# A change to a kernel

A Trainium2 kernel in Tile. Each change is traced through the code before it is run; then its result is given, and at the end why.

## The reference

~~~python
import math
import jax, jax.numpy as jnp
from jax import lax
import numpy as np
D_MODEL = 1024
BATCH = 1
SEQ = 1024
DEPTH = 2
N_A_LAYERS = DEPTH // 2
N_B_LAYERS = DEPTH - N_A_LAYERS
CONV_WIDTH = 31
N_HEADS = 16
N_KV_HEADS = 4
HEAD_DIM = 64
Q_PER_KV = N_HEADS // N_KV_HEADS
WINDOW = 128
BLOCK = 128
ROPE_DIM = HEAD_DIM // 4
ROPE_THETA = 500000.0
D_FF = 4 * D_MODEL
PLE_DIM = 256
DEEPNORM_ALPHA = (2 * DEPTH) ** 0.25
DEEPNORM_BETA = (8 * DEPTH) ** -0.25
LN_EPS = 1e-5
kernel_name = "yoco_conformer_swa_sink_deepnorm"
def layer_norm(x, g, b):
    xf = x.astype(jnp.float32)
    mu = jnp.mean(xf, axis=-1, keepdims=True)
    var = jnp.mean(jnp.square(xf - mu), axis=-1, keepdims=True)
    y = (xf - mu) * lax.rsqrt(var + LN_EPS)
    return (y * g.astype(jnp.float32) + b.astype(jnp.float32)).astype(x.dtype)
def rope_tables(seq_len):
    pos = jnp.arange(seq_len, dtype=jnp.float32)
    inv_freq = ROPE_THETA ** (-jnp.arange(0, ROPE_DIM, 2, dtype=jnp.float32) / ROPE_DIM)
    ang = pos[:, None] * inv_freq[None, :]
    return jnp.cos(ang)[:, None, :], jnp.sin(ang)[:, None, :]
def partial_rope(t, cos, sin):
    half = ROPE_DIM // 2
    x1 = t[..., :half].astype(jnp.float32)
    x2 = t[..., half:ROPE_DIM].astype(jnp.float32)
    rot = jnp.concatenate([x1 * cos - x2 * sin, x2 * cos + x1 * sin], axis=-1).astype(t.dtype)
    return jnp.concatenate([rot, t[..., ROPE_DIM:]], axis=-1)
def conformer_conv(x, w_in, b_in, w_dw, b_dw, ln_g, ln_b, w_out, b_out):
    h = x @ w_in + b_in
    a, gate = jnp.split(h, 2, axis=-1)
    h = a * jax.nn.sigmoid(gate)
    h = lax.conv_general_dilated(
        h, w_dw[:, None, :], window_strides=(1,), padding=[(CONV_WIDTH - 1, 0)],
        dimension_numbers=("NWC", "WIO", "NWC"), feature_group_count=D_MODEL) + b_dw
    h = jax.nn.silu(layer_norm(h, ln_g, ln_b))
    return h @ w_out + b_out
def shared_banded_kv(x, w_k, w_v, cos, sin):
    B, T, _ = x.shape
    nb = T // BLOCK
    k = partial_rope((x @ w_k).reshape(B, T, N_KV_HEADS, HEAD_DIM), cos, sin)
    v = (x @ w_v).reshape(B, T, N_KV_HEADS, HEAD_DIM)
    def band(t):
        tb = t.reshape(B, nb, BLOCK, N_KV_HEADS, HEAD_DIM)
        prev = jnp.pad(tb, ((0, 0), (1, 0), (0, 0), (0, 0), (0, 0)))[:, :-1]
        return jnp.concatenate([prev, tb], axis=2)
    return band(k), band(v)
def band_mask(nb):
    n = jnp.arange(nb)[:, None, None]
    a = jnp.arange(BLOCK)[None, :, None]
    s = jnp.arange(2 * BLOCK)[None, None, :]
    qpos = n * BLOCK + a
    kpos = (n - 1) * BLOCK + s
    rel = qpos - kpos
    return (kpos >= 0) & (rel >= 0) & (rel < WINDOW)
def swa_sink_attention(x, w_q, sinks, w_o, kk, vv, cos, sin):
    B, T, _ = x.shape
    nb = T // BLOCK
    q = partial_rope((x @ w_q).reshape(B, T, N_HEADS, HEAD_DIM), cos, sin)
    q = q.reshape(B, nb, BLOCK, N_KV_HEADS, Q_PER_KV, HEAD_DIM)
    scores = jnp.einsum("bnqkgd,bnskd->bnkgqs", q, kk,
                        preferred_element_type=jnp.float32) * (1.0 / math.sqrt(HEAD_DIM))
    mask = band_mask(nb)[None, :, None, None]
    scores = jnp.where(mask, scores, -jnp.inf)
    sink = sinks.astype(jnp.float32).reshape(1, 1, N_KV_HEADS, Q_PER_KV, 1, 1)
    lse = jnp.logaddexp(jax.nn.logsumexp(scores, axis=-1, keepdims=True), sink)
    probs = jnp.exp(scores - lse).astype(vv.dtype)
    out = jnp.einsum("bnkgqs,bnskd->bnqkgd", probs, vv)
    return out.reshape(B, T, N_HEADS * HEAD_DIM) @ w_o
def sq_relu_mlp(x, w_up, w_down):
    return jnp.square(jax.nn.relu(x @ w_up)) @ w_down
def setup_inputs(seed: int = 0) -> dict:
    key = jax.random.key(seed)
    ks = jax.random.split(key, 32)
    f32 = jnp.float32
    def nrm(k, shape, scale):
        return jax.random.normal(k, shape, f32) * scale
    def gain(k, shape):
        return 1.0 + 0.02 * jax.random.normal(k, shape, f32)
    D = D_MODEL
    HD = N_HEADS * HEAD_DIM
    KVD = N_KV_HEADS * HEAD_DIM
    return {
        "x": nrm(ks[0], (BATCH, SEQ, D), 1.0),
        "p": nrm(ks[1], (DEPTH, BATCH, SEQ, PLE_DIM), 1.0),
        "conv_w_in": nrm(ks[2], (N_A_LAYERS, D, 2 * D), D ** -0.5),
        "conv_b_in": nrm(ks[3], (N_A_LAYERS, 2 * D), 0.02),
        "conv_w_dw": nrm(ks[4], (N_A_LAYERS, CONV_WIDTH, D), CONV_WIDTH ** -0.5),
        "conv_b_dw": nrm(ks[5], (N_A_LAYERS, D), 0.02),
        "conv_ln_g": gain(ks[6], (N_A_LAYERS, D)),
        "conv_ln_b": nrm(ks[7], (N_A_LAYERS, D), 0.02),
        "conv_w_out": nrm(ks[8], (N_A_LAYERS, D, D), D ** -0.5 * DEEPNORM_BETA),
        "conv_b_out": nrm(ks[9], (N_A_LAYERS, D), 0.02),
        "kv_w_k": nrm(ks[10], (D, KVD), D ** -0.5),
        "kv_w_v": nrm(ks[11], (D, KVD), D ** -0.5),
        "attn_w_q": nrm(ks[12], (N_B_LAYERS, D, HD), D ** -0.5),
        "attn_sinks": nrm(ks[13], (N_B_LAYERS, N_HEADS), 0.5),
        "attn_w_o": nrm(ks[14], (N_B_LAYERS, HD, D), HD ** -0.5 * DEEPNORM_BETA),
        "mix_ln_g": gain(ks[15], (DEPTH, D)),
        "mix_ln_b": nrm(ks[16], (DEPTH, D), 0.02),
        "mlp_w_up": nrm(ks[17], (DEPTH, D, D_FF), D ** -0.5),
        "mlp_w_down": nrm(ks[18], (DEPTH, D_FF, D), D_FF ** -0.5 * DEEPNORM_BETA),
        "mlp_ln_g": gain(ks[19], (DEPTH, D)),
        "mlp_ln_b": nrm(ks[20], (DEPTH, D), 0.02),
        "ple_w_proj": nrm(ks[21], (DEPTH, PLE_DIM, D), PLE_DIM ** -0.5),
        "ple_w_gate": nrm(ks[22], (DEPTH, D, D), D ** -0.5),
    }
def reference(x, p, conv_w_in, conv_b_in, conv_w_dw, conv_b_dw, conv_ln_g, conv_ln_b,
              conv_w_out, conv_b_out, kv_w_k, kv_w_v, attn_w_q, attn_sinks, attn_w_o,
              mix_ln_g, mix_ln_b, mlp_w_up, mlp_w_down, mlp_ln_g, mlp_ln_b,
              ple_w_proj, ple_w_gate):
    T = x.shape[1]
    cos, sin = rope_tables(T)
    kk = vv = None
    for i in range(DEPTH):
        if i < N_A_LAYERS:
            y = conformer_conv(x, conv_w_in[i], conv_b_in[i], conv_w_dw[i], conv_b_dw[i],
                               conv_ln_g[i], conv_ln_b[i], conv_w_out[i], conv_b_out[i])
        else:
            if i == N_A_LAYERS:
                kk, vv = shared_banded_kv(x, kv_w_k, kv_w_v, cos, sin)
            j = i - N_A_LAYERS
            y = swa_sink_attention(x, attn_w_q[j], attn_sinks[j], attn_w_o[j], kk, vv, cos, sin)
        x = layer_norm(DEEPNORM_ALPHA * x + y, mix_ln_g[i], mix_ln_b[i])
        x = layer_norm(DEEPNORM_ALPHA * x + sq_relu_mlp(x, mlp_w_up[i], mlp_w_down[i]),
                       mlp_ln_g[i], mlp_ln_b[i])
        x = x + (p[i] @ ple_w_proj[i]) * jax.nn.sigmoid(x @ ple_w_gate[i])
    return x
_drawn_inputs = setup_inputs
def setup_inputs(seed=0):
    import zlib
    import numpy as np
    out = dict(_drawn_inputs(seed))
    spreads = {}
    factors = {'conv_b_in': 8.0,
     'conv_b_dw': 7.799,
     'conv_ln_g': 8.0,
     'conv_ln_b': 8.0,
     'conv_b_out': 4.578,
     'attn_sinks': 8.0}
    for name, (base, spread) in spreads.items():
        noise = np.random.default_rng([zlib.crc32(name.encode()), seed]).standard_normal(out[name].shape)
        drawn = base * np.exp(spread * noise) if base else spread * noise
        out[name] = __import__('jax').numpy.asarray(drawn.astype(out[name].dtype))
    for name, factor in factors.items():
        out[name] = (out[name] * factor).astype(out[name].dtype)
    return out
~~~

## The kernel

This version passes the check below. Parts that the changes do not touch are left out, as marked.

~~~python
import contextlib
import numpy as np
import concourse.bacc as _bacc
import concourse.bass as bass
import concourse.tile as tile
from concourse import mybir
from concourse.bass_utils import run_bass_kernel_spmd as _run
F32 = mybir.dt.float32
F32R = mybir.dt.float32r
AF = mybir.ActivationFunctionType
ALU = mybir.AluOpType
AXIS = mybir.AxisListType.X
P = 128
T = 1024
D = 1024
KB = D // P
NT = T // P
HT = 512
# ... lines 19 to 21 left out
ROPE = 16
# ... lines 23 to 25 left out
NFF = 4 * D // P
# ... lines 27 to 32 left out
EC = SHIFTS * P
# ... lines 34 to 42 left out
PLAIN = 2
# ... lines 44 to 46 left out
GATE_GROUPS = (
    (((0, 1, 2, 3), (4, 5, 6, 7)), ((0, 1, 2, 3), (4, 5, 6, 7))),
    (((0, 1, 2, 3), (4, 5, 6, 7)), ((0, 1, 2, 3), (4, 5), (6,), (7,))),
)
PAIRS = ((0, 1), (2, 3), (4, 5), (6, 7))
MIX_GROUPS = (
    (((0, 1, 2, 3), (4, 5, 6, 7)), PAIRS), (PAIRS, PAIRS),
# ... lines 54 to 60 stand in the diff
GATE_PLAIN = (0, 1, 2, 3), (0, 1, 2, 3)
MADE = (5, 6)
GATE_TAG = "t"
# ... lines 64 to 72 stand in the diff
URGENT = 200
PLAN = (
    {
        0: [("query", 0, 0, (1,))], 1: [("query", 0, 1, (1,))], 2: [("query", 0, 2, (1,))],
        3: [("query", 1, 0, (0,))], 4: [("query", 1, 1, (0,))], 5: [("query", 1, 2, (0,))],
        6: [("load",)], 7: [("query", 1, 0, (1,))],
    },
# ... lines 80 to 85 left out
LANDING = dict(scr=4000.0, qd=5000.0, kd=5000.0, ad=5500.0, zd=6500.0, wsum=5000.0, proj=4500.0, xsp=4000.0, hid=4500.0, gpart=4500.0)
# ... lines 87 to 101 left out
def _np_rearrange(a, pat, kw):
# ... lines 103 to 106 left out
    for g, n in zip(left, a.shape):
# ... lines 108 to 118 left out
    a = a.reshape(shape).transpose([names.index(k) for g in right for k in g])
    return a.reshape([int(np.prod([size[k] for k in g])) for g in right])
class Buf:
    def __init__(self, tag, shape, dtype, space):
# ... lines 123 to 126 left out
        self.end = 0.0
        self.cells = {}
class View:
# ... lines 130 to 134 left out
    def __getitem__(self, k):
        if not isinstance(k, tuple):
            k = (k,)
        p = self.parts
        if isinstance(k[0], slice):
# ... lines 140 to 180 left out
class Recorder:
    def __init__(self):
        self.ops = []
# ... lines 184 to 191 left out
    def slots(self, tag, names):
        self.tags[tag] = dict(free=[(0.0, n) for n in names], queue=[])
# ... lines 194 to 197 left out
        o.deps, o.outs, o.bufs, o.left, o.ready, o.end = {}, [], {}, 0, 0.0, 0.0
# ... lines 199 to 203 left out
    def tile(self, tag, shape, dtype=F32, space="SB"):
        b = Buf(tag, list(shape), dtype, space)
        o = self._op("alloc", "alloc", (), {})
        o.alloc = b
        b.maker = o
        return View(b, np.arange(int(np.prod(shape[1:]))).reshape(shape[1:]), shape[0])
# ... lines 210 to 245 left out
    def later(self, by):
        self.offset += by
        yield
        self.offset -= by
# ... lines 250 to 281 left out
    def schedule(self):
# ... lines 283 to 305 left out
        order = []
# ... lines 307 to 446 left out
class Emit:
# ... lines 448 to 456 left out
    def sb(self, tag, dt=F32, n=HT):
        return self.nc.tile(tag, (P, n), dt)
# ... lines 459 to 467 left out
    def prep(self, ap, blocks=None, gate=None):
        nc = self.nc
        raw = nc.tile("raw", (P, 1024), F32)
        wh = nc.tile("wh", (P, 1024), F32R)
        wl = nc.tile("wl", (P, 1024), F32R)
        if blocks:
            for j, kb in enumerate(blocks):
                cs = slice(j * 256, (j + 1) * 256)
# ... lines 476 to 508 left out
    def transpose4(self, srcs, slack=0.0):
# ... lines 510 to 517 left out
    def spot(self, q, t):
        sl = (slice(None), slice(4 * q, 4 * q + 4), slice(t * P, (t + 1) * P))
        return self.xTh[sl], self.xTl[sl]
# ... lines 521 to 528 left out
    def row_forms(self, xt, t):
        nc = self.nc
        tt, sub, add = nc.vector.tensor_tensor, ALU.subtract, ALU.add
# ... lines 532 to 548 left out
        s3 = self.sb("z")
        tt(out=s3, in0=r[0], in1=p0, op=sub)
        s2 = self.sb("z")
        tt(out=s2, in0=p1, in1=s3, op=sub)
# ... lines 553 to 555 left out
        tt(out=r[0], in0=s2, in1=r[0], op=add)
# ... lines 557 to 559 left out
        tt(out=r[1], in0=r[1], in1=s2, op=sub)
# ... lines 561 to 563 left out
        for n, at in ((3, t), (4, t - 4)):
# ... lines 565 to 603 left out
    def tok_group(self, tiles, us, last=False):
        pss = [self.ps() for t in tiles]
        for u, (wh, wl) in enumerate(us):
# ... lines 607 to 632 left out
    def load_xT(self, h, kb, queue):
        raw = self.xraw[kb, h] = self.sb("XA"[h])
# ... lines 635 to 637 left out
    def differences(self, k):
        tt = self.nc.vector.tensor_tensor
        b11, b12, b21, b22 = (self.xraw[kb, h] for kb in (k, k + 4) for h in range(2))
        tt(out=b12, in0=b12, in1=b11, op=ALU.subtract)
        tt(out=b22, in0=b22, in1=b12, op=ALU.subtract)
        tt(out=b11, in0=b22, in1=b11, op=ALU.subtract)
        tt(out=b21, in0=b21, in1=b22, op=ALU.subtract)
# ... lines 645 to 650 left out
            hi = self.sb("B", F32R)
# ... lines 652 to 655 left out
    def conv(self):
# ... lines 657 to 679 left out
                both = self.sb("zz", F32R, 2 * HT)
# ... lines 681 to 689 left out
        def conv_in(c):
            us = ws.get(2)
            for h in (0, 1) if c == 0 else (1, 0):
                pp = [self.ps() for s in range(2)]
                def part(s, kb):
                    wh, wl = us[kb // 4]
                    o = (kb % 4) * 256 + (1 - s) * P
                    tr = [(wh[:, o : o + P], wl[:, o : o + P], *self.xs(kb, h * HT, HT))]
                    self.mm3(pp[s], tr, kb == 0, kb == KB - 1)
# ... lines 699 to 718 left out
        def conv_seven(c):
            B = {
# ... lines 721 to 726 left out
            def part(ps, tag):
                v = self.sb(tag)
                nc.scalar.activation(v, ps, AF.Identity, bias=ba[:, c : c + 1], scale=1.0)
                return v
# ... lines 731 to 769 left out
        def taps(c):
            for jj in range(2):
                pss = [self.ps() for k in range(2)]
                for j in range(2):
# ... lines 774 to 781 left out
                    for k in range(2):
                        e = self.sb("E", F32R, EC)
                        if c == 7 or (c, jj) == (6, 1):
                            raw = self.sb("B", n=EC // 2)
                        elif k:
                            raw = spread[:, j * EC // 2 : (j + 1) * EC // 2]
                        else:
                            raw = self.sb("bo", n=EC // 2)
# ... lines 790 to 802 left out
                y = self.sb("A")
# ... lines 804 to 836 left out
        def reload(q, cols):
            for h in range(2):
                for f in range(PH):
                    k = h * PH + f
                    at = slice(q * HT + cols.start, q * HT + cols.stop)
# ... lines 842 to 879 left out
        last = None
# ... lines 881 to 884 left out
        ready = 4 * (PLAIN - 1)
        made = 0
        for n in range(32 + LAG):
# ... lines 888 to 902 left out
            if n == 30 + LAG:
                last = nc.ops[-1]
# ... lines 905 to 921 left out
        for h in range(2):
            conv_ln(h)
            done.append(self.xTl.buf.last)
        self.x = []
        for t in range(NT):
            xt = self.pair("BE"[t // 4])
            for q in range(2):
                with nc.after((last, done[0])[t // 4]):
# ... lines 930 to 936 left out
    def embed(self, i, cols, tag, tiles=None):
        for k in self.embed_tiles(i, cols, tag, tiles):
            pass
    def embed_tiles(self, i, cols, tag, tiles=None):
# ... lines 941 to 944 left out
        for n, (q, w) in enumerate(zip(cols, wk)):
            for t in tiles[n] if tiles else range(NT):
                ps = self.ps()
                tr = []
                for kb in range(2):
                    tk = slice(t * P, (t + 1) * P)
                    cs = slice(kb * HT, (kb + 1) * HT)
                    tr.append((pk[kb][0][:, tk], pk[kb][1][:, tk], w[0][:, cs], w[1][:, cs]))
# ... lines 953 to 960 left out
    def mix_out(self, i, w, gb, gate):
# ... lines 962 to 964 left out
        for cc in range(2):
            us = ws.get(4)
            for g in MIX_GROUPS[i][cc]:
                pss = self.tok_group(g, us, last=g is MIX_GROUPS[i][cc][-1])
                for ps, t in zip(pss, g):
# ... lines 970 to 973 left out
    def square(self, src, tag="t"):
# ... lines 975 to 977 left out
        sq = r if src.buf.space == bass.MemoryType.PSUM else src
        nc.scalar.activation(sq, r, AF.Square)
        return sq
    def store(self, i, f, what, src):
        o = f % 4 // 2 * HT
        self.nc.sync.dma_start(self.hid[i][f // 4, what][:, o : o + HT], src)
    def keep(self, i, f, c, new=True):
        nc = self.nc
        sub, add = ALU.subtract, ALU.add
        w = nc.tile("zz", (P, 1024), F32)
        s1, s2 = w[:, 0:HT], w[:, HT : 2 * HT]
        nc.vector.tensor_tensor(out=s1, in0=c[0, 1], in1=c[1, 1], op=add)
        self.store(i, f, "s1", s1)
        if new:
            self.store(i, f, (1, 1), c[1, 1])
        nc.vector.tensor_tensor(out=s2, in0=s1, in1=c[0, 0], op=sub)
        self.store(i, f, "s2", s2)
        s3, s4 = c[0, 1], c[1, 0] if not new else s1 if f >= NFF - 4 else self.sb("t")
        nc.vector.tensor_tensor(out=s3, in0=c[0, 0], in1=s3, op=sub)
        self.store(i, f, "s3", s3)
        if new:
            self.store(i, f, (0, 0), c[0, 0])
        nc.vector.tensor_tensor(out=s4, in0=c[1, 0], in1=s2, op=sub)
        self.store(i, f, "s4", s4)
        if new:
            self.store(i, f, (1, 0), c[1, 0])
    def head_forms(self, i, f):
        c = {}
        o = f % 4 // 2 * HT
        for k, tag in (((0, 1), "v"), ((1, 1), "z"), ((0, 0), "A"), ((1, 0), "z")):
            c[k] = self.sb(tag)
            self.nc.sync.dma_start(c[k], self.hid[i][0, k][:, o : o + HT])
# ... lines 1010 to 1028 stand in the diff
        b = {}
        for j, q, tag in ((0, 0, "v"), (0, 1, "A"), (1, 1, "z"), (1, 0, "z")):
            b[j, q] = self.sb(tag)
            cols = slice(k % 2 * HT, (k % 2 + 1) * HT)
            nc.sync.dma_start(b[j, q], self.d["w_gate"][1, q, 2 * j + k // 2][:, cols])
        b11, b12, b22, b21 = b.values()
        sub = ALU.subtract
        cols = slice(k * HT, (k + 1) * HT)
        nc.slack = LOADED
        hs = {}
        for n, out, x, y in ((1, b11, b12, b11), (3, b12, b22, b12), (2, b22, b22, b11), (4, b21, b21, b22)):
            nc.vector.tensor_tensor(out=out, in0=x, in1=y, op=sub)
            hs[n] = out
        for n in (3, 1, 4, 2):
# ... lines 1043 to 1045 left out
            nc.vector.tensor_tensor(out=lo, in0=hs[n], in1=hi.bitcast(F32), op=sub)
            nc.sync.dma_start(self.gpart[n, 1][:, cols], hs[n])
        nc.slack = 0.0
    def gate_plain(self, n, k):
        nc = self.nc
        q, j = ((0, 0), (0, 1), (1, 1))[n - 5]
        cols = slice(k * HT, (k + 1) * HT)
        v, hi = self.sb("A"), self.sb(GATE_TAG, F32R)
# ... lines 1054 to 1057 left out
        nc.sync.dma_start(self.gpart[n, 0][:, cols], hi.bitcast(F32))
        nc.sync.dma_start(self.gpart[n, 1][:, cols], v)
        nc.slack = 0.0
    def gate_made(self, n, u):
        nc = self.nc
        w = nc.tile("wh", (P, 1024), F32R), nc.tile("wl", (P, 1024), F32R)
        for k in range(2):
# ... lines 1065 to 1074 stand in the diff
        self.mm3(ps, [
            (wh[:, kb * P : (kb + 1) * P], wl[:, kb * P : (kb + 1) * P], *self.xs(kb, h * HT, HT)) for kb in range(KB)
        ])
        return self.square(ps)
    def pair_units(self, srcs):
        nc = self.nc
        raw, S = {}, {}
        L, R = slice(0, HT), slice(HT, 2 * HT)
        def slot(srcs, parts):
            wh = nc.tile("wh", (P, 1024), F32R)
            wl = nc.tile("wl", (P, 1024), F32R)
            for s, c in zip(srcs, parts):
                nc.scalar.copy(wh[:, c], s)
                nc.vector.tensor_tensor(out=wl[:, c], in0=s, in1=wh[:, c].bitcast(F32), op=ALU.subtract)
            return wh, wl
        def load(k):
            raw[k] = nc.tile("raw", (P, 1024), F32)
            nc.sync.dma_start(raw[k], srcs[k])
        def u0():
            load(0)
            wh = nc.tile("wh", (P, 1024), F32R)
            wl = nc.tile("wl", (P, 1024), F32R)
            nc.scalar.copy(wh, raw[0])
            nc.vector.tensor_tensor(out=wl, in0=raw[0], in1=wh.bitcast(F32), op=ALU.subtract)
            return wh, wl
        def u1():
            load(1)
            S[1], S[2] = self.sb("g"), self.sb("g")
            nc.vector.tensor_tensor(out=S[1], in0=raw[1][:, L], in1=raw[1][:, R], op=ALU.add)
            nc.vector.tensor_tensor(out=S[2], in0=S[1], in1=raw[0][:, L], op=ALU.subtract)
            return slot((S[2], S[1]), (L, R))
        def u2():
            S[3], S[4] = self.sb("g"), self.sb("g")
            nc.vector.tensor_tensor(out=S[3], in0=raw[0][:, L], in1=raw[1][:, L], op=ALU.subtract)
            nc.vector.tensor_tensor(out=S[4], in0=raw[0][:, R], in1=S[2], op=ALU.subtract)
            return slot((S[3], S[4]), (L, R))
        def u3():
            return slot((raw[1][:, R],), (L,))
        return [u0, u1, u2, u3]
    def half_product(self, u, half, B, ps=None):
        wh, wl = u
# ... lines 1116 to 1118 left out
        self.mm3(ps, [
            (wh[:, o + k * P : o + (k + 1) * P], wl[:, o + k * P : o + (k + 1) * P], *B[k]) for k in range(4)
        ], not more, True, more)
        return ps
    def token_forms(self, tags):
        nc = self.nc
        def quarter(k, h):
            return [x[:, k, h * HT : (h + 1) * HT] for x in (self.xTh, self.xTl)]
        def f(x):
            return x.bitcast(F32)
        def tt(a, b, op, out=None):
            o = self.sb("z") if out is None else out
            nc.vector.tensor_tensor(out=o, in0=a, in1=b, op=op)
            return o
        def two(tag):
            return self.pair(tag, F32R)
        forms = {j: [None] * 4 for j in range(1, 5)}
        raw = {}
        sub, add = ALU.subtract, ALU.add
        for k in range(4):
            b11, b12, b21, b22 = quarter(k, 0), quarter(k, 1), quarter(k + 4, 0), quarter(k + 4, 1)
            t1 = tt(f(b12[0]), f(b11[0]), sub)
            lo = tt(f(b12[1]), f(b11[1]), sub)
            tt(t1, lo, add, t1)
            t2 = tt(f(b22[0]), t1, sub)
            tt(t2, f(b22[1]), add, t2)
            for j, r in ((2, t2), (1, t1)):
                forms[j][k] = two(tags[j])
                self.split(r, *forms[j][k])
            raw[k] = t2
            t3 = tt(t2, f(b11[0]), sub)
            tt(t3, f(b11[1]), sub, t3)
            forms[3][k] = two(tags[3])
            self.split(t3, *forms[3][k])
            t4 = tt(f(b21[0]), t2, sub)
            tt(t4, f(b21[1]), add, t4)
            forms[4][k] = two(tags[4])
            self.split(t4, *forms[4][k])
        return forms
    def mlp(self, i):
        nc, d, ws = self.nc, self.d, self.ws
        tags, xtags = (dict(zip((2, 1, 3, 4), "XAEB")), "EB") if i == 0 else (dict(zip((2, 1, 3, 4), "XEAB")), "AB")
        first, pairs = list(range(HEAD[i])), list(range(HEAD[i], NFF, 2))
        ws.add(*[d["w_up"][i, f] for f in first])
        for f in pairs:
            ws.add(*self.pair_units([d["w_up"][i, f + k] for k in range(2)]))
        us = ws.get(len(first))
        for h in range(2):
            for f in first:
                self.store(i, f, (f % 2, h), self.up(f, h, us[f]))
        ws.done(len(first))
# ... lines 1170 to 1182 left out
        for m, f in enumerate(pairs):
# ... lines 1184 to 1199 left out
            prod(w34, 1, plain[1, 1], p)
            c12 = self.square(p, "z")
            prod(w, 0, T[4], r)
            ws.done(2)
            self.square(plus(c21, r), "z")
            with nc.later(DEFER if f == pairs[-1] else 0):
                self.keep(i, f, {(0, 0): c11, (0, 1): c12, (1, 0): c21, (1, 1): c22})
# ... lines 1207 to 1213 stand in the diff
            if m in GATE_SUMS[i]:
                self.gate_sums(GATE_SUMS[i].index(m) + i * len(GATE_SUMS[0]))
            if f == NFF - FIRST:
                ops = self.first_operands(i)
        self.x = []
# ... lines 1219 to 1225 stand in the diff
            self.down_seven(i, cs, None if n else ops, n == len(DOWN) - 1)
    def add_to(self, t, q, ps):
        xt = self.x[t][q]
        if (t, q) in self.begun:
            self.nc.vector.tensor_tensor(out=xt, in0=xt, in1=ps, op=ALU.add)
        else:
            self.begun.add((t, q))
            self.nc.scalar.copy(xt, ps)
    def form(self, src, tag=None, spot=None):
        hs = slice(0, HT), slice(HT, 2 * HT)
        if spot:
            a, h, j = spot
            rows, cols = slice(4 * a + 2 * j, 4 * a + 2 * j + 2), hs[h]
            self.split(src.rearrange("p (k t) -> p k t", k=2), self.xTh[:, rows, cols], self.xTl[:, rows, cols])
            return [(self.xTh[:, k, cols], self.xTl[:, k, cols]) for k in range(rows.start, rows.stop)]
        if tag:
            f = [self.pair(tag, F32R) for k in range(2)]
        else:
            j = self.turn % KB
            self.turn += 1
            f = [(self.xTh[:, j, c], self.xTl[:, j, c]) for c in hs]
        if isinstance(src, list) or tag:
            for k, c in enumerate(hs):
                self.split(src[k] if isinstance(src, list) else src[:, c], *f[k])
        else:
            self.split(src, self.xTh[:, j, :], self.xTl[:, j, :])
        return f
    def part(self, ps, A, B, t, start=True, stop=True, more=False):
        tk = slice(t * P, (t + 1) * P)
        self.mm3(ps, [(a[0][:, tk], a[1][:, tk], *b) for a, b in zip(A, B)], start, stop, more)
    def quarter(self, tag, ap):
# ... lines 1257 to 1345 stand in the diff
            ws.add(*[d["w_gate"][i, cc, u] for u in range(4)])
        for cc in range(2):
            us = ws.get(4)
            cs = slice(cc * HT, (cc + 1) * HT)
            for g in GATE_GROUPS[i][cc]:
                if i == 1 and cc == 1 and NT - 1 in g:
                    self.last_tile(us, cs)
                    break
                pss = self.tok_group(g, us)
                for ps, t in zip(pss, g):
                    xt = self.x[t][cc]
                    pr = self.sb("t")
                    nc.sync.dma_start(pr, self.proj[i][t][:, cs])
# ... lines 1359 to 1362 left out
                    if i == 1:
                        nc.sync.dma_start(d["out"][t * P : (t + 1) * P, cs], xt)
                    else:
                        h, f = t // PH, t % PH
                        nc.sync.dma_start(self.xsp[h][f : T // 2 : PH, cs], xt)
# ... lines 1368 to 1370 left out
    def ple_seven(self, i):
        nc, d, ws = self.nc, self.d, self.ws
        w = d["w_gate"][i]
        order = [[w[0, 0], w[0, 1]], [w[0, 2], w[0, 3]]]
        made = {n: [lambda n=n, u=u: self.gate_made(n, u) for u in range(2)] for n in range(1, 8)}
        order = [made[n] if n in MADE else [w[q, j], w[q, j + 1]] for n, q, j in ((5, 0, 0), (6, 0, 2))]
        order += [made[2], made[1], made[7] if 7 in MADE else [w[1, 2], w[1, 3]], made[3], made[4]]
        ws.add(*[u for p in order for u in p])
# ... lines 1379 to 1383 left out
        def part(ps, A, us, t, more=False, cols=slice(0, HT)):
            tr = []
            for k in range(4):
                o = k % 2 * HT
                ws_ = slice(o + cols.start, o + cols.stop)
                tr.append((*A[t][k], *[x[:, ws_] for x in us[k // 2]]))
            self.mm3(ps, tr, not more, True, more)
        def finish(t, q, src, cols=slice(0, HT)):
            n = cols.stop - cols.start
            at = slice(q * HT + cols.start, q * HT + cols.stop)
            pr = self.sb("t")[:, 0:n]
            nc.sync.dma_start(pr, self.proj[i][t][:, at])
            s = src if src.buf.space != bass.MemoryType.PSUM else self.sb("t")[:, 0:n]
# ... lines 1397 to 1400 left out
            nc.sync.dma_start(d["out"][t * P : (t + 1) * P, at], xt)
# ... lines 1402 to 1409 left out
        one = [self.ps() for t in range(4)]
        c11 = []
        for t in range(4):
            part(one[t], plain[0, 0], us, t)
            c11.append(copy(one[t], "t"))
            self.split(self.rows[t][1].rearrange("p (a b) -> p a b", a=4), *self.spot(0, t))
        ws.done(2)
        us = ws.get(2)
        for t in range(4):
            ps = self.ps()
            part(ps, plain[1, 0], us, t)
# ... lines 1421 to 1424 left out
        for t in range(4):
            part(one[t], F[2], us, t, True)
            c21.append(copy(one[t], "g"))
# ... lines 1428 to 1430 left out
        for t in range(4):
            part(one[t], F[1], us, t, True)
            c22.append(copy(one[t], "z"))
        ws.done(2)
        us = ws.get(2)
        for t in range(4):
            part(one[t], F[4], us, t, True)
            finish(t, 1, one[t])
        ws.done(2)
        us = ws.get(2)
        two = [self.ps() for t in range(5)]
        pieces = [(t, two[t], slice(0, HT)) for t in range(3)]
        pieces += [(3, two[3 + k][:, 0:256], slice(k * 256, (k + 1) * 256)) for k in range(2)]
        for t, ps, cols in pieces:
# ... lines 1445 to 1448 left out
        for t, ps, cols in pieces:
# ... lines 1450 to 1473 left out
    def part_rows(self, u, h):
        wh, wl = u
# ... lines 1476 to 1486 left out
    def keep_query_rows(self, pair, row, first, step, h):
        cols = slice(h * HT, (h + 1) * HT)
        end = first + (P - 1) * step + 1
# ... lines 1490 to 1494 left out
    def keep_key_rows(self, pair, parts, row, first, step, h):
        cols = slice(h * HT, (h + 1) * HT)
        n = parts.stop - parts.start
        end = first + (n - 1) * step + 1
# ... lines 1499 to 1505 left out
        pair = [self.sb("A", F32R) for k in range(2)]
        self.scaled_split(src, *pair)
        self.keep_query_rows(pair, row, first, step, h)
    def rope_queries(self, x1, x2, h):
        nc = self.nc
        cs, sn = (v[:, h * HT : (h + 1) * HT] for v in self.rt)
# ... lines 1512 to 1517 left out
    def keep_keys(self, k, ps, h):
        nc = self.nc
        hi, lo = (self.sb("A", F32R) for j in range(2))
# ... lines 1521 to 1525 left out
        cs, sn = (v[:, h * HT : (h + 1) * HT] for v in self.rt)
# ... lines 1527 to 1543 left out
        src = self.dram(self.qd, rows, tk, lambda a: a.rearrange("(h r) t -> r h t", r=P)[:, 4 * g : 4 * g + 4, tk], P)
# ... lines 1545 to 1550 left out
        src = self.dram(
            self.kd, (*range(5), *range(8, 13)), slice(lo, hi),
            lambda a: a.rearrange("(g r) (k t) -> r g k t", r=P, k=2)[:, g, :, lo:hi], P,
        )
# ... lines 1555 to 1569 left out
    def attention(self):
# ... lines 1571 to 1590 left out
        def rest(s, c, halves):
# ... lines 1592 to 1629 left out
        for gp in range(2):
            before = None
            for n in range(NT):
                tk = slice(n * P, (n + 1) * P)
                if gp and n % 2 == 0:
                    v = nc.tile("zz", (P, 1024), F32).rearrange("p (k t) -> p k t", k=4)
                    nc.sync.dma_start(v, self.ad.rearrange("p (k t) -> p k t", k=4)[:, :, n * P : (n + 2) * P])
                    for m in range(2):
                        to = slice((n + m) * P, (n + m + 1) * P)
# ... lines 1639 to 1676 left out
    def scores(self, n, g, q, keys):
# ... lines 1678 to 1682 left out
        for jj in range(2):
# ... lines 1684 to 1689 left out
            if n == 0:
                mask = self.mask.unsqueeze(1).to_broadcast([P, 2, P])
                nc.vector.tensor_tensor(out=dst, in0=ps[:, :, 0:P], in1=mask, op=ALU.add)
                continue
# ... lines 1694 to 1708 left out
    def values(self, s, n, gl, gp, before, vd):
        nc = self.nc
        pp = self.transpose4([s[:, h, 0:P] for h in range(4)])
        pT = [self.sb("A", F32R) for j in range(2)]
        self.split(pp, *pT)
        po = self.ps("pv")
        def v(x):
            return x[:, gl].rearrange("p s e -> p (s e)")
        tr = [(v((before or vd)[0]), p) for p in pT]
        if n:
            for p in pT:
                m = self.sb("A", F32R)
                nc.gpsimd.affine_select(
                    out=m, in_=p, pattern=[[0, 4], [1, P]], compare_op=ALU.is_ge, fill=0.0, base=0, channel_multiplier=-1
                )
                tr.append((v(vd[1]), m))
        for i, (l, r) in enumerate(tr):
            nc.tensor.matmul(po, l, r, start=i == 0, stop=i == len(tr) - 1)
        pv = po.rearrange("p (a e t) -> p a e t", a=2, e=2)
        if not gl:
            self.held = self.sb("t").rearrange("p (a t) -> p a t", a=4)
        s = self.held[:, 2 * gl : 2 * gl + 2]
        for e in range(2):
            r = slice(e * HD, (e + 1) * HD)
            nc.scalar.copy(s[r], pv[0:HD, :, e, :])
            nc.vector.tensor_tensor(out=s[r], in0=s[r], in1=pv[HD:P, :, e, :], op=ALU.add)
        if not gl:
            return
        tk = slice(n * P, (n + 1) * P)
        if gp:
            sl = (slice(None), slice(4, 8), tk)
            self.split(self.held, self.xTh[sl], self.xTl[sl])
            return
        nc.sync.dma_start(self.ad.rearrange("p (k t) -> p k t", k=4)[:, :, tk], self.held)
    def program(self):
        nc = self.nc
        for tag, n in SLOTS.items():
            nc.slots(tag, [f"{tag}{i}" for i in range(n)])
        for i in range(2):
            for t in range(NT):
                nc.slots(f"proj{i}_{t}", [f"proj{i}_{t}"])
        for h in range(2):
            nc.slots(f"xsp{h}", [f"xsp{h}"])
        for c in range(8):
            for j in range(2):
                nc.slots(f"scr{c}_{j}", [f"scr{c}_{j}"])
        self.proj = [[nc.tile(f"proj{i}_{t}", (P, D), F32, bass.MemoryType.DRAM) for t in range(NT)] for i in range(2)]
        self.xsp = [nc.tile(f"xsp{h}", (T // 2, D), F32, bass.MemoryType.DRAM) for h in range(2)]
        for i in range(2):
            for t in range(NT):
                nc.slots(f"mid{i}_{t}", [f"mid{i}_{t}"])
            for c in range(NC):
                for k in range(8):
                    nc.slots(f"hid{i}_{c}_{k}", [f"hid{i}_{c}_{k}"])
        for k in ("qd", "kd", "ad", "zd"):
            nc.slots(k, [k])
        self.qd = nc.tile("qd", (NH * P, T), F32, bass.MemoryType.DRAM)
        self.kd = nc.tile("kd", (4 * P, 2 * T), F32, bass.MemoryType.DRAM)
        self.ad = nc.tile("ad", (P, 4 * T), F32, bass.MemoryType.DRAM)
        self.mid = [[nc.tile(f"mid{i}_{t}", (P, D), F32, bass.MemoryType.DRAM) for t in range(NT)] for i in range(2)]
        forms = [(0, 0), (0, 1), (1, 0), (1, 1), "s1", "s2", "s3", "s4"]
        self.hid = [
            {
                (c, v): nc.tile(f"hid{i}_{c}_{k}", (P, 1024), F32, bass.MemoryType.DRAM)
                for c in range(NC) for k, v in enumerate(forms)
# ... lines 1774 to 1783 stand in the diff
        gate = {n: nc.tile(n, (P, 4 * HT), F32, bass.MemoryType.DRAM) for n in names}
        self.gpart = {(n, k): gate[f"gpart{n}_{k}"] for n in range(1, 8) for k in range(2)}
        self.ws = Stream(self)
        self.setup()
        self.conv()
        self.mlp(0)
        self.ple(0)
# ... lines 1791 to 1795 left out
    def run(self):
        tc = self.tc
        self.program()
        with (
            tc.tile_pool(name="sb", bufs=1) as sb,
            tc.tile_pool(name="psum", bufs=1, space=bass.MemoryType.PSUM) as pp,
            tc.tile_pool(name="dram", bufs=1, space=bass.MemoryType.DRAM) as dr,
        ):
            pools = {"SB": sb, "PSUM": pp, "DRAM": dr}
            count = [0]
            def make(b):
                count[0] += 1
                return pools[b.space].tile(b.shape, b.dtype, tag=b.slot, name=f"{b.slot}_{count[0]}")
            self.nc.issue(tc, make)
def layout(a):
# ... lines 1811 to 1820 left out
    r["xT"] = c(x[phased].T.reshape(KB, P, T))
# ... lines 1822 to 1856 left out
    def rows(w, heads, dims):
        w = w.reshape(KB, P, -1, HD)[:, :, heads][:, :, :, dims]
        return w.reshape(KB, P, -1).transpose(1, 0, 2)
# ... lines 1860 to 1862 left out
    rest = [slice(ROPE * k, ROPE * (k + 1)) for k in range(1, 4)]
    blocks = [rows(wq, every, e) for e in turned]
    blocks += [rows(wq, slice(8 * s, 8 * s + 8), e) for s in range(2) for e in rest]
    r["w_q"] = c(np.stack(blocks).reshape(8, P, 1024))
    keys = np.concatenate([rows(wk, every, e) for e in (*turned, *rest)], axis=2)
    r["w_k"] = c(keys.reshape(P, KB, 2, P).transpose(2, 0, 1, 3).reshape(2, P, 1024))
# ... lines 1869 to 1875 left out
    r["w_up"] = c(wu.reshape(2, KB, P, NFF, P).transpose(0, 3, 2, 1, 4).reshape(2, NFF, P, 1024))
# ... lines 1877 to 1891 left out
~~~

## The check

Each version is built for the chip and then run in the instruction-level simulator with its race detector on. The run must end, and the outputs must be finite and agree with the reference within bounds. A version can fail by a data race, a semaphore race, a deadlock, NaN or inf, wrong values, a read of memory that it has not written, or a refusal by the build. The simulator fills memory that was never written with NaN and refuses most reads of bytes that still belong to an earlier tile. Tile gives a tile its slot at its first write; tiles of one tag take their slots in the order in which the code first writes them, while other ready work may be reordered; a deadlock over slots is found when the kernel is built.

## Change 1, to the kernel above

~~~diff
--- before.py
+++ after.py
@@ -54,7 +54,7 @@
 )
 SLOTS = dict(raw=2, wh=WSLOTS, wl=WSLOTS, zz=1, A=9, B=8, X=8, E=4, bo=2, g=4, z=4, t=5, v=1, sm=16,
              ps=6, tr=2, sc=0, pv=0)
-LATE = 100
+LATE, NORM_STEP = 100, 150
 AHEAD = 300
 EARLIER = 8
 GATE_SUMS = (7, 9), (7, 9)
@@ -64,9 +64,10 @@
 EMBED_BY = 150
 HELD, HELD_BY = 6, 200
 HEAD = (4, 2)
-HEAD_FORMS, SUMS, FIRST, DEFER = 2, (4, 6), 8, 300
+HEAD_FORMS, SUMS, FIRST, DEFER = 2, (4, 5, 10, 11), 8, 300
 NC = 8
-DOWN = (0,), (1, 2), (3, 4), (5, 6), (7,)
+DOWN = (0, 1, 2), (3, 4), (5, 6, 7)
+SUMMED = (0, 7)
 GRAIN = 64
 WARM = 7
 EARLY = 2
@@ -1010,19 +1011,19 @@
         self.nc.slack = LOADED
         self.keep(i, f, c, False)
         self.nc.slack = 0.0
-    def down_sums(self, i, k):
+    def down_sums(self, i, c, k):
         nc = self.nc
         cols = slice(k * HT, (k + 1) * HT)
         b = {}
         for j, q, tag in ((0, 0, "v"), (0, 1, "A"), (1, 1, "z"), (1, 0, "z")):
             b[j, q] = self.sb(tag)
-            nc.sync.dma_start(b[j, q], self.d["w_down"][i, 0, j, q][:, cols])
+            nc.sync.dma_start(b[j, q], self.d["w_down"][i, c, j, q][:, cols])
         b11, b12, b22, b21 = b.values()
         sub = ALU.subtract
         nc.slack = LOADED
         for n, out, x, y in ((1, b11, b12, b11), (3, b12, b22, b12), (2, b22, b22, b11), (4, b21, b21, b22)):
             nc.vector.tensor_tensor(out=out, in0=x, in1=y, op=sub)
-            nc.sync.dma_start(self.wsum[i][n][:, cols], out)
+            nc.sync.dma_start(self.wsum[i, c, n][:, cols], out)
         nc.slack = 0.0
     def gate_sums(self, k):
         nc = self.nc
@@ -1065,10 +1066,13 @@
             nc.sync.dma_start(w[k].bitcast(F32), self.gpart[n, k][:, u * 1024 : (u + 1) * 1024])
         return w
     def first_operands(self, i):
-        return [[
-            self.form(self.quarter("zz", src), spot=(0, 1, j))
-            for j, src in enumerate((self.hid[i][0, (0, 0)], self.d["w_down"][i, 0, 0, 0]))
-        ]]
+        def at(h, tags, srcs):
+            return [self.form(self.quarter(tag, src), spot=(0, h, j)) for j, (tag, src) in enumerate(zip(tags, srcs))]
+        hid, w = self.hid[i], self.d["w_down"][i, 0]
+        return (
+            at(1, ("zz", "zz"), (hid[0, (0, 0)], w[0, 0])),
+            lambda: at(0, ("raw", "wl"), (hid[0, (1, 0)], w[1, 0])),
+        )
     def up(self, f, h, u):
         wh, wl = u
         ps = self.ps()
@@ -1207,7 +1211,8 @@
             if 0 <= m - HEAD_FORMS < len(first) // 2:
                 self.head_forms(i, first[2 * (m - HEAD_FORMS)])
             if m in SUMS:
-                self.down_sums(i, SUMS.index(m))
+                n = SUMS.index(m)
+                self.down_sums(i, SUMMED[n // 2], n % 2)
             if m in GATE_PLAIN[i]:
                 at = GATE_PLAIN[i].index(m) + i * len(GATE_PLAIN[0])
                 self.gate_plain(5 + at // 4, at % 4)
@@ -1219,7 +1224,7 @@
         for t in range(NT):
             self.x.append(self.pair(xtags[t // 4]))
         self.begun = set()
-        self.turn = 0
+        self.turn = KB // 2
         for k in range(3):
             nc.move("tr", "ps")
         for n, cs in enumerate(DOWN):
@@ -1257,89 +1262,100 @@
         v = self.nc.tile(tag, (P, 1024), F32)
         self.nc.sync.dma_start(v, ap)
         return v
-    def down_seven(self, i, cs, ready, end):
+    def down_seven(self, i, cs, begin, end):
         nc, d = self.nc, self.d
         sub = ALU.subtract
-        n = len(cs)
-        def A(tag, what):
-            return [self.quarter(tag, self.hid[i][c, what]) for c in cs]
-        def B(tag, j, q):
-            return [self.quarter(tag, d["w_down"][i, c, j, q]) for c in cs]
-        def S(k):
-            return [self.quarter("wl", self.wsum[i][k])]
-        def halves(tag):
-            return [[self.sb(tag), self.sb(tag)] for c in cs]
-        def tt(out, a, b, op):
-            for o, x, y in zip(out, a, b):
-                if not any(isinstance(v, list) for v in (o, x, y)):
-                    nc.vector.tensor_tensor(out=o, in0=x, in1=y, op=op)
-                    continue
-                o, x, y = (v if isinstance(v, list) else [v[:, 0:HT], v[:, HT : 2 * HT]] for v in (o, x, y))
-                for k in range(2):
-                    nc.vector.tensor_tensor(out=o[k], in0=x[k], in1=y[k], op=op)
+        made = [c for c in cs if (i, c, 1) in self.wsum]
+        rest = [c for c in cs if c not in made]
+        order = made + rest if begin else rest + made
+        def A(c, what, tag="wh"):
+            return self.quarter(tag, self.hid[i][c, what])
+        def B(c, j, q):
+            return self.quarter("wl", d["w_down"][i, c, j, q])
+        def S(c, k):
+            return self.quarter("wl", self.wsum[i, c, k])
+        def two(v):
+            return v if isinstance(v, list) else [v[:, 0:HT], v[:, HT : 2 * HT]]
+        def tt(out, a, b):
+            if not any(isinstance(v, list) for v in (out, a, b)):
+                nc.vector.tensor_tensor(out=out, in0=a, in1=b, op=sub)
+                return out
+            for o, x, y in zip(two(out), two(a), two(b)):
+                nc.vector.tensor_tensor(out=o, in0=x, in1=y, op=sub)
             return out
-        def spot(a, b, x, h):
-            return [[self.form(v, spot=(x, h, j)) for j, v in enumerate(p)] for p in zip(a, b)]
         def formed(a, b, own=False):
             tags = self.hid_tags if own else (None, None)
-            return [[self.form(v, t) for v, t in zip(p, tags)] for p in zip(a, b)]
+            return [self.form(v, t) for v, t in zip((a, b), tags)]
         def product(ops, to, bank=None, last=False):
             new = bank is None
             bank = [self.ps() for t in range(4)] if new else bank
             if last and to == [(0, 1)]:
                 for k in range(3):
                     nc.move("ps", "tr")
+            for k, ab in enumerate(ops):
+                for t in range(4):
+                    self.part(bank[t], *ab, t, new and k == 0, k == len(ops) - 1, not new)
             for t in range(4):
-                for k, ab in enumerate(ops):
-                    self.part(bank[t], *ab, t, new and k == 0, k == n - 1, not new)
                 for h, q in to:
                     self.add_to(t + 4 * h, q, bank[t])
             for t in range(4 if last else 0):
-                with nc.later(LATE if to == [(0, 1)] else 0):
+                with nc.later(LATE + NORM_STEP * t if to == [(0, 1)] else 0):
                     self.layer_norm(t + 4 * to[0][0], gb)
             return bank
         def residual(h, q):
-            for t in range(4 * h, 4 * h + 4):
+            for t in range(4 * h, 4 * h + 4) if begin else ():
                 nc.gpsimd.dma_start(self.x[t][q], self.mid[i][t][:, q * HT : (q + 1) * HT], accum_op=ALU.add)
-        if ready:
-            one = product(ready, [(0, 0)])
-            product(spot(A("wh", (1, 0)), B("wl", 1, 0), 0, 0), [(0, 0)])
-            residual(0, 0)
-            product(spot(A("wh", "s2"), S(2), 1, 0), [(1, 0)], one)
-            product(spot(A("wh", "s1"), S(1), 1, 1), [(1, 1)], one)
-            product(spot(A("wh", "s4"), B("wl", 1, 1), 0, 1), [(0, 1)], one)
-            residual(0, 1)
-            two = product(spot(A("wh", "s3"), S(3), 1, 0), [(1, 1)])
-            residual(1, 1)
-            product(spot(A("raw", (1, 1)), S(4), 1, 1), [(1, 0)], two)
-            residual(1, 0)
-            return
-        a11, b11 = A("wh", (0, 0)), B("wl", 0, 0)
-        one = product(formed(a11, b11), [(0, 0)])
-        product(formed(A("raw", (1, 0)), B("wl", 1, 0)), [(0, 0)])
-        b12 = B("wl", 0, 1)
-        b22 = halves("t")
-        for v, c in zip(b22, cs):
+        def each(f, own=False):
+            return [formed(*f(c), own) for c in order]
+        b11, b12, b22, t3 = {}, {}, {}, {}
+        t1, t2 = b11, b12
+        def first(c):
+            b11[c] = B(c, 0, 0)
+            return A(c, (0, 0)), b11[c]
+        def sums(c, n, t):
+            return S(c, n) if c in made else t[c]
+        ops = [begin[0]] if begin else []
+        ops += [formed(*first(c)) for c in order[len(ops):]]
+        one = product(ops, [(0, 0)])
+        ops = [begin[1]()] if begin else []
+        ops += [formed(A(c, (1, 0), "raw"), B(c, 1, 0)) for c in order[len(ops):]]
+        product(ops, [(0, 0)])
+        residual(0, 0)
+        s2 = {c: (A(c, "s2"), S(c, 2)) for c in order if begin and c in made}
+        for c in rest:
+            b12[c] = B(c, 0, 1)
+        for c in rest:
+            b22[c] = [self.sb("t"), self.sb("t")]
             for k in range(2):
-                nc.sync.dma_start(v[k], d["w_down"][i, c, 1, 1][:, k * HT : (k + 1) * HT])
-        t3 = tt(halves("g"), b22, b12, sub)
-        s2 = A("wh", "s2")
-        t1 = tt(b11, b12, b11, sub)
-        t2 = tt(b12, b22, t1, sub)
-        product(formed(s2, t2), [(1, 0)], one)
-        product(formed(A("wh", "s1"), t1), [(1, 1)], one)
-        s4 = A("wh", "s4")
+                nc.sync.dma_start(b22[c][k], d["w_down"][i, c, 1, 1][:, k * HT : (k + 1) * HT])
+        for c in rest:
+            t3[c] = [self.sb("z"), self.sb("z")]
+        s2.update({c: [A(c, "s2")] for c in order if c not in s2})
+        for c in rest:
+            tt(t3[c], b22[c], b12[c])
+            tt(b11[c], b12[c], b11[c])
+            tt(b12[c], b22[c], t1[c])
+        product([formed(*s2[c]) if len(s2[c]) > 1 else formed(*s2[c], sums(c, 2, t2)) for c in order], [(1, 0)], one)
+        product(each(lambda c: (A(c, "s1"), sums(c, 1, t1))), [(1, 1)], one)
+        s4 = [A(c, "s4") for c in order]
         self.seven = end and i == 1
         if self.seven:
             self.rows = [None] * 4
             self.rforms = {n: [None] * 4 for n in range(1, 5)}
         if end:
             gb = self.load_row("g", d["mlp_g"][i : i + 1]), self.load_row("g", d["mlp_b"][i : i + 1])
-        product(formed(s4, b22), [(0, 1)], one, last=end)
-        two = product(formed(A("wh", "s3"), t3, end), [(1, 1)])
-        a22, b21 = A("raw", (1, 1)), B("wl", 1, 0)
-        t4 = tt(b21, b21, t2, sub)
-        product(formed(a22, t4, end), [(1, 0)], two, end)
+        product([formed(a, b22[c] if c in b22 else B(c, 1, 1)) for a, c in zip(s4, order)], [(0, 1)], one, last=end)
+        residual(0, 1)
+        two_ = product(each(lambda c: (A(c, "s3"), sums(c, 3, t3)), end), [(1, 1)])
+        residual(1, 1)
+        def fourth(c):
+            a22 = A(c, (1, 1), "wh" if end else "raw")
+            if c in made:
+                return a22, S(c, 4)
+            b21 = B(c, 1, 0)
+            return a22, tt(b21, b21, t2[c])
+        product(each(fourth, end), [(1, 0)], two_, end)
+        residual(1, 0)
     def ple(self, i):
         nc, d, ws = self.nc, self.d, self.ws
         for cc in range(2):
@@ -1774,10 +1790,10 @@
             }
             for i in range(2)
         ]
-        for i in range(2):
-            for k in range(1, 5):
-                nc.slots(f"wsum{i}_{k}", [f"wsum{i}_{k}"])
-        self.wsum = [{k: nc.tile(f"wsum{i}_{k}", (P, 1024), F32, bass.MemoryType.DRAM) for k in range(1, 5)} for i in range(2)]
+        names = {(i, c, k): f"wsum{i}_{c}_{k}" for i in range(2) for c in SUMMED for k in range(1, 5)}
+        for n in names.values():
+            nc.slots(n, [n])
+        self.wsum = {k: nc.tile(n, (P, 1024), F32, bass.MemoryType.DRAM) for k, n in names.items()}
         names = [f"gpart{n}_{k}" for n in range(1, 8) for k in range(2)]
         for n in names:
             nc.slots(n, [n])
~~~

### Trace

1. The diff in order.
- `LATE, NORM_STEP = 100, 150`: scheduling offsets.
- `SUMS` becomes (4, 5, 10, 11). `DOWN` becomes (0,1,2), (3,4), (5,6,7). New `SUMMED = (0, 7)`.
- `down_sums` takes a chunk c and reads `w_down[i, c, j, q]`; it writes `self.wsum[i, c, n]`. Tags v, A, z.
- `first_operands` returns a pair: ready forms in `spot=(0, 1, j)` via zz, and a lambda forming into `spot=(0, 0, j)` via raw and wl.
- `mlp`: the call of `down_sums`, and `self.turn = KB // 2` in place of 0.
- `down_seven` is rewritten: wh/wl/raw quarters, t3 on tag z, `b22` on t, rows of xTh/xTl as operands, PSUM banks `one` and `two_`, accumulating DMAs from `mid`.
- `program`: DRAM tags `wsum{i}_{c}_{k}`, 16 of them.

2. Constants. NORM_STEP only enters `nc.later(LATE + NORM_STEP * t ...)`, giving 100, 250, 400, 550. It shifts priority and changes no operand.

3. Who writes wsum? `n = SUMS.index(m)`: m=4 gives (chunk 0, half 0), m=5 gives (0, 1), m=10 gives (7, 0), m=11 gives (7, 1). `pairs` has 14 or 15 entries (HEAD 4 or 2, NFF 32), so m=11 is reached. Both halves of forms 1 to 4 are written for chunks 0 and 7 before `down_seven` reads `self.wsum[i, c, k]`. `made` tests `(i, c, 1) in self.wsum`, which holds for c = 0 and 7 only. Every key read exists. This closes.

4. The sums themselves. n=1 is b12-b11, n=3 is b22-b12 with that t1 in b12, and n=2 is b22-b11 with b11 = t1. For n=3 the inputs are the b22 and b12 buffers, and b12 is still raw, since t1 went into b11. So n=3 = b22-b12, n=2 = b22-t1, n=4 = b21-t2. In `down_seven` the rest path gives t3 = b22-b12, t1 into b11, t2 into b12 = b22-t1, and t4 = b21-t2. The two paths agree, so the algebra closes.

5. Product loop. `for k, ab in enumerate(ops): for t in range(4)` now interleaves four accumulation groups. Each t has its own `bank[t] = self.ps()`, one whole 512-column fp32 bank. The start flag is `new and k == 0` and the stop flag `k == len(ops) - 1`. The Trainium skill's page on PSUM says a first matmul clears written-bits only in its own bank and quadrants, so groups in separate banks do not disturb each other. This closes.

6. Residuals. In group 0, `residual(0, 0)` follows the second product into (0,0), `residual(0, 1)` follows s4's product, `residual(1, 1)` follows s3's, and `residual(1, 0)` the last. Each (t, q) is already in `begun`, by the first `nc.scalar.copy(xt, ps)`. Later groups run `else ()`. The residual is added once and closes.

7. Slots. Group 0 holds in wl: b11 and b12 of chunks 1 and 2 (four), plus one transient S(0, k) or b21. WSLOTS is in the diff's context only by name; its number is left out. S(0, 2) is read by a split that needs no b12, so it can be freed first. t3 takes 2x2 = 4 of z=4; b22 takes 4 of t=5. The printed lines show no certain cycle.

8. Operand rows in xTh/xTl. Do any two live operands of one product share a row? xTh has KB = 8 rows of 1024. Untagged `form` takes `j = self.turn % KB`, writes the whole row `self.xTh[:, j, :]`, and increments turn. A spot form with (a=0, h, j) writes rows 2j and 2j+1, columns `hs[h]`.

9. First product of group 0. begin[0] lies in rows 0-3, columns 512:1024. `order` = [0, 1, 2] and `order[len(ops):]` = [1, 2]. Chunk 1 forms take turn 4 and 5 (rows 4, 5); chunk 2 takes turn 6 and 7 (rows 6, 7). No overlap. turn is now 8.

10. Second product of group 0. `ops = [begin[1]()]` runs the lambda at once: A of chunk 0 goes to rows 0, 1 and B of chunk 0 to rows 2, 3, columns 0:512. Then `ops += [formed(A(c, (1, 0), "raw"), B(c, 1, 0)) for c in order[len(ops):]]` runs. Chunk 1's A takes turn 8, so j = 0, and writes all of row 0, columns 0:512 included; its B takes row 1. Chunk 2's A takes row 2 and its B row 3. Only after that does `product(ops, [(0, 0)])` issue matmuls.

11. Could the product read chunk 0's forms before they are overwritten? The part calls with `ops[0]` are recorded after all six forms. A read follows the last recorded writer of its cells, and the tuples are plain views of xTh and xTl with no copy. Could a tag divert the forms? `own` is False, so `tags = (None, None)` and the else branch of `form` is taken. No line between the products resets turn. The overwrite is not avoided.

12. Effect. For k=0 of the second product, the moving and stationary operands are: stationary row 0 cols 0:512 (chunk 1's A, first half) with row 2 cols 0:512 (chunk 2's A, first half), and stationary row 1 cols 0:512 (chunk 1's B) with row 3 cols 0:512 (chunk 2's B). Chunk 0's A(1,0) times B(1,0) is lost, and products of A with A and B with B enter instead. They have valid shapes and finite numbers. They land in `self.x[t][0]` for t = 0..3, in both layers.

13. Later products for comparison. s2 of group 0 uses turn 12 to 17: rows 4, 5, 6, 7, 0, 1, six distinct rows. s1 uses rows 2 to 7. Groups of two use four rows. Only step 10's product clobbers itself. The ordering of the writes and reads is ordinary dependency, so no race arises from it.

14. Weighing. The row overwrite happens on every schedule, since program order fixes it. The replaced product is one of sixteen terms of that quarter, and squared-activation forms multiplied with each other are large; layer norm does not cancel it. The hi/lo splits point to tight accuracy. A slot shortage in wl stays possible only through an unseen number. The forecast is finite, wrong outputs.

Verdict before the run: it gives wrong values (chance of passing: 6 in 100).

### Result

The version gave wrong values.

~~~text
output 0 (1, 1024, 1024): relative error 8.919e-01 (under 2e-2 is asked for); farthest at (0, 219, 258): 4.51137638092041 for -2.508368968963623
~~~

## Trying a fix

Step 10 found it: turns 8 to 11 overwrite `begin[1]()`'s rows 0 to 3 before the (0, 0) product. The output's 8.919e-01 against 2e-2, farthest at (0, 219, 258), fits that finite wrong product. Turn must restart at 4, leaving rows 0 to 3 to the early forms.

~~~diff
--- before.py
+++ after.py
@@ -1319,4 +1319,6 @@
         one = product(ops, [(0, 0)])
         ops = [begin[1]()] if begin else []
+        if begin:
+            self.turn = KB // 2
         ops += [formed(A(c, (1, 0), "raw"), B(c, 1, 0)) for c in order[len(ops):]]
         product(ops, [(0, 0)])
~~~

Chunks 1 and 2 now take rows 4 to 7, last read by the first product, so chunk 0's forms survive. Turn then stands at 8; the s2 forms take rows 0 to 5 and the s1 forms rows 6, 7 and 0 to 3, distinct within each product. No tile is added. The new waits point only to earlier matmuls, though the changed order could expose a slot cycle or an unseen second fault. Chance of passing: 86 in 100.

The patched version passed the check.

The pass confirms the cause and that the patch cures it, though the patched version was not run on a chip. In the first group, the second product's forms for chunks 1 and 2 now wait for the first product's matmuls on those same chunks. Placing the `begin[1]()` forms in rows 4 to 7 would also avoid the overlap of rows, but would make the early forms wait.

## Why change 1 failed

The rule comes from the code: those operands of one product that are placed in `xTh` and `xTl` must sit in distinct cells (row and columns) until its matmuls are issued. Before the change the first group was `(0,)` with every operand in a spot, so no untagged form shared a product with one. Program order fixes the overwrite, so a chip would compute the same wrong product (not run).

The trace in hindsight. Steps 8 to 12 decided it, and the row numbers there recount correctly. Step 4 is false in "n=3 is b22-b12 with that t1 in b12": t1 is in b11, as the same step says next, and its conclusion stands. In step 14, "squared-activation forms multiplied with each other are large" and "The hi/lo splits point to tight accuracy" were guesses; the message asks for only 2e-2. Step 7 left the number of wl slots open because WSLOTS is left out; the version built and ran, so no deadlock was found, and the patched version keeps the same slots. The trace named no second fault, and the patched version showed none.

To carry over. When a change widens a group so that fixed-place operands share a product with operands placed by a rotating counter, run the counter through every such product and compare the cells (row and columns) written before its matmuls are issued.
